# A change to a kernel

A Trainium2 kernel in raw Bass. Each change is traced through the code before it is run; then its result is given, and at the end why.

## The inputs

From the reference program:

~~~python
D_MODEL = 2048
BATCH = 1
SEQ = 256
DEPTH = 2
CHUNK = 64
N_MIXERS = 2
N_A = (DEPTH + N_MIXERS - 1) // N_MIXERS
N_B = DEPTH // N_MIXERS
NORM_EPS = 1e-6
SGU_BLOCK = 128
SGU_WIDTH = 2 * D_MODEL
SGU_GROUPS = 16
SGU_GROUP_DIM = SGU_WIDTH // SGU_GROUPS
MLA_HEADS = 16
Q_LORA_RANK = 448
KV_LORA_RANK = 512
QK_NOPE_DIM = 128
QK_ROPE_DIM = 64
V_HEAD_DIM = 128
MLA_WIDTH = MLA_HEADS * V_HEAD_DIM
ROPE_THETA = 10000.0
Q_BLOCK = 128
DEPTH_2 = 1
HG_HEADS = 8
HG_KDIM = 128
HG_VDIM = 128
HG_QF = HG_HEADS * HG_KDIM
HG_WIDTH = HG_HEADS * HG_VDIM
HG_CHUNK = 64
AT_HEADS = 16
AT_KV_HEADS = 2
AT_HEAD_DIM = 64
AT_GROUP = AT_HEADS // AT_KV_HEADS
AT_WIDTH = AT_HEADS * AT_HEAD_DIM
AT_KV_WIDTH = AT_KV_HEADS * AT_HEAD_DIM
WINDOW = 128
BLOCK = 128
D_FF = 4 * D_MODEL
EPS = 1e-6
SPLIT_SIZES = (HG_QF, HG_QF, HG_WIDTH, HG_WIDTH, AT_WIDTH, AT_KV_WIDTH, AT_KV_WIDTH, D_MODEL, D_MODEL)
D_IN = sum(SPLIT_SIZES)
_drawn_inputs = setup_inputs
def setup_inputs(seed=0):
    out = dict(first_inputs(seed))
    for name, value in second_inputs(seed + 1).items():
        if name != "x":
            out[name + "_2"] = value
    return out
def setup_inputs(seed=0):
    import zlib
    import numpy as np
    out = dict(_drawn_inputs(seed))
    spreads = {}
    factors = {'ada_b': 2.765,
     'sgu_norm_g': 5.411,
     'sgu_b_s': 4.506,
     'mla_q_norm_g': 7.779,
     'mla_kv_norm_g': 3.465,
     'q_norm_2': 3.831,
     'k_norm_2': 5.216,
     'sinks_2': 27.317}
    for name, (base, spread) in spreads.items():
        noise = np.random.default_rng([zlib.crc32(name.encode()), seed]).standard_normal(out[name].shape)
        drawn = base * np.exp(spread * noise) if base else spread * noise
        out[name] = __import__('jax').numpy.asarray(drawn.astype(out[name].dtype))
    for name, factor in factors.items():
        out[name] = (out[name] * factor).astype(out[name].dtype)
    return out
~~~

## The kernel

This version passes the check below. Parts that the changes do not touch are left out, as marked.

~~~python
from collections import namedtuple
from contextlib import ExitStack, contextmanager
import concourse.bass as bass
import numpy as np
from concourse import mybir
ALU = mybir.AluOpType
ACT = mybir.ActivationFunctionType
F32 = mybir.dt.float32
F32R = mybir.dt.float32r
BF16 = mybir.dt.bfloat16
U32 = mybir.dt.uint32
AX = mybir.AxisListType.X
P = 128
T = 2
S = 256
D = 2048
KT = D // P
W2 = 4096
NB = 512
EPS = 1e-6
RAWS = 4
# ... lines 22 to 28 stand in the diff
C_ID, C_TRI, C_ROPE, C_MASK, C_DIST, C_SLOPE, C_SIN, C_EVEN, C_END = 0, 128, 256, 512, 896, 1280, 1296, 1552, 1554
A_C, A_PRE, A_POST, A_MIX, A_FFN, A_KVG, A_ROWS = 0, 16, 48, 80, 96, 112, 116
B_ADA, B_BS, B_QG, B_ROWS = 0, 96, 112, 116
def constants():
    c = np.zeros((P, C_END), np.float32)
# ... lines 34 to 53 left out
    def __init__(self, base=0):
        self.base, self.each, self.turn = base, 0, None
# ... lines 56 to 61 left out
        self.raw, self.chunk, self.acc, self.stg, self.tg, self.ada, self.nrm, self.dv, self.ac, self.po, self.head, self.swa, self.hg, self.sq, self.kept, self.bsq, self.sums, self.read, self.parts = self.by.values()
# ... lines 63 to 72 left out
        c.turn, c.base = None, start[k] + n_turns * c.each
# ... lines 74 to 129 left out
OPENING = opening_chunks()
# ... lines 131 to 200 left out
def build(nc, d, out):
    ctx = ExitStack()
    with ctx:
        def sb(name, shape, dt=F32):
            return ctx.enter_context(nc.sbuf_tensor(name, shape, dt))
        def sem(name):
            return ctx.enter_context(nc.semaphore(name))
        cst = sb("cst", [P, C_END])
        va, vb = sb("va", [P, A_ROWS]), sb("vb", [P, B_ROWS])
# ... lines 210 to 219 left out
        rows = sb("rows", [P, 272])
        ss, var, sd, rstd = (sb(k, [P, T]) for k in ("ss", "var", "sd", "rstd"))
# ... lines 222 to 229 left out
        hi = ctx.enter_context(nc.sbuf_tensor("hi", [P, CHUNKS, CW], F32R, align_bytes=2 * CW))
        lo = ctx.enter_context(nc.sbuf_tensor("lo", [P, CHUNKS, CW], F32R, align_bytes=2 * CW))
        x = sb("x", [P, T, D])
        v = sb("v", [P, T, W2])
        with nc.sbuf_tensor("y", [P, T, D], F32) as y:
# ... lines 235 to 241 left out
        with nc.sbuf_tensor("ws", [P, 16, P], F32) as ws, nc.sbuf_tensor("wt", [P, 16, P], F32) as wt, \
                nc.sbuf_tensor("gain", [P, W2], F32) as gain:
            xt = gain[:, :].rearrange("p (k s) -> p k s", k=KT)
        with ExitStack() as over:
            def ov(name, shape):
                return over.enter_context(nc.sbuf_tensor(name, shape, F32))
# ... lines 248 to 263 left out
        b_hi = ctx.enter_context(nc.sbuf_tensor("b_hi", [P, KT, S], F32R, align_bytes=2 * CW))
        b_lo = ctx.enter_context(nc.sbuf_tensor("b_lo", [P, KT, S], F32R, align_bytes=2 * CW))
# ... lines 266 to 286 left out
        ps = ctx.enter_context(nc.psum_tensor("ps", [P, 8, NB], F32))
# ... lines 288 to 290 left out
        small_landed, x_landed, gain_landed, rows_landed = (sem(k) for k in ("small_landed", "x_landed", "gain_landed", "rows_landed"))
# ... lines 292 to 296 left out
        t_turned, t_kept, t_hi, t_lo = (sem(k) for k in ("t_turned", "t_kept", "t_hi", "t_lo"))
        n_ss, n_var, n_sd, n_rstd, n_out = (sem(k) for k in ("n_ss", "n_var", "n_sd", "n_rstd", "n_out"))
# ... lines 299 to 301 left out
        c_ready, kr_kept = sem("c_ready"), sem("kr_kept")
# ... lines 303 to 327 left out
        def load(sp, n, *parts):
# ... lines 329 to 331 left out
            for place, source, adds in parts:
                sp.dma_start(place(raw[:, k, :]), source).then_inc(landed[k], adds)
# ... lines 334 to 336 left out
        def sp_block(sp, n, w, col, k0=0, slabs=4, ada=None, half=0):
            for g in range(slabs):
                load(sp, n, (whole(), kslab(w, k0 + g, col), LAND))
                if ada is not None and g % 2:
                    load(sp, n, (whole(), kslab(ada[0], 2 * half + g // 2, ada[1]), LAND))
        def sp_pairs(sp, n, w, col, n_turns, k0=0, slabs=4, ada=None):
            for i in range(n_turns):
                for b in range(2):
                    a = None if ada is None else (ada[0], i * NB + ada[1])
                    sp_block(sp, n, w, i * (2 * NB) + (col + b * NB), k0, slabs, a, b)
        @block.sync
        def _(sp):
            n = Counts()
            sp.wait_ge(set_up, 2)
            ra, rb = tf[:, 0, 0:P], tf[:, 0, P:2 * P]
            sp.dma_start(ra[A_C:A_C + 16], d["c"].rearrange("a (r q) -> (a r) q", q=P)).then_inc(first_landed, 16)
            sp.dma_start(cst[:, 0:P], d["constants"][:, 0:P]).then_inc(first_landed, 16)
            small = [
                (ra[A_PRE:A_PRE + 32], d["pre_g"].rearrange("a (r q) -> (a r) q", q=P)),
                (ra[A_POST:A_POST + 32], d["post_g"].rearrange("a (r q) -> (a r) q", q=P)),
                (ra[A_MIX:A_MIX + 16], d["norm_mix_2"].rearrange("a (r q) -> (a r) q", q=P)),
                (ra[A_FFN:A_FFN + 16], d["norm_ffn_2"].rearrange("a (r q) -> (a r) q", q=P)),
# ... lines 359 to 365 stand in the diff
            first_col = lambda j: W2 + j * NB if j < 8 else (j - 8) * NB
            for r, slab in enumerate(OPENING_SLABS):
                if r == 1:
                    for place, source in small:
                        sp.dma_start(place, source).then_inc(small_landed, 16)
                if r == len(OPENING_SLABS) // 2:
                    sp.dma_start(cst[:, P:C_END], d["constants"][:, P:C_END]).then_inc(constants_landed, 16)
                if slab[0] == "w":
                    c0, c1 = OPENING[2 * slab[1]], OPENING[2 * slab[1] + 1]
                    if c0.block == c1.block:
                        rows_w = w.rearrange("(k p) n -> p k n", p=P)[:, 2 * c0.group:2 * c0.group + 4, bass.ds(first_col(c0.block), NB)]
                        load(sp, n, (whole(), rows_w, LAND))
                    else:
                        load(sp, n, *((lambda s, e=e: whole()(s)[:, 2 * e:2 * e + 2, :], kslab(w, c.group, first_col(c.block), NB, 2), LAND // 2)
                                      for e, c in enumerate((c0, c1))))
                elif slab[0] == "a":
                    load(sp, n, *((lambda s, e=e: whole()(s)[:, :, e * S:(e + 1) * S], kslab(ada0, slab[2], e * D + slab[1] * S, S), LAND // 2)
                                  for e in range(2)))
                else:
                    load(sp, n, (whole(), kslab(ada0, slab[1], 8 * NB), LAND))
            wo = d["sgu_w_out"][0]
            for j, (m, col, k0) in enumerate(((w, 2 * W2, 0), (w, D, 0), (w, 2 * W2 + D, 0), (wo, 0, 0), (wo, 0, 4))):
                if j == 1:
                    for b in range(4):
                        for g in range(4):
                            load(sp, n, (whole(), kslab(m, g, col + b * NB), LAND))
                            if g:
                                s = 3 * b + g - 1
                                sums = kslab(ada0, s, 9 * NB) if s < 4 else kslab(ada1, s % 4, (s // 4 - 1) * NB)
                                load(sp, n, (whole(), sums, LAND))
                elif j < 4:
                    sp_pairs(sp, n, m, col, 2, k0=k0, ada=(ada1, (2 * j - 2) * NB) if j else (ada0, 10 * NB))
            for b in range(4):
                for g in range(4):
                    load(sp, n, (whole(), kslab(wo, 4 + g, b * NB), LAND))
                    if g in ((1, 2) if b == 3 else (1, 3)):
                        load(sp, n, (whole(), kslab(ada1, 2 * (b % 2) + (1 if g > 1 else 0), (6 + b // 2) * NB), LAND))
            w = d["mla_w_in"][0]
            for g in range(8):
                if g < 4:
                    load(sp, n, (whole(), kslab(w, g, 448), LAND))
                else:
                    load(sp, n, (lambda s: whole()(s)[:, :, 0:448], kslab(w, g - 4, 0, 448), LAND))
# ... lines 409 to 424 stand in the diff
                col, k0 = i // 2 * 1024, i % 2 * 2
                c0 = 0 if kind == "k" else P
                return [(lambda s, k=k: s[:, e * CW + k * NB:e * CW + (k + 1) * NB].rearrange("p (j n) -> p j n", j=4),
                         ukv[:, k0 + k, col:col + 1024].rearrange("p (j n) -> p j n", n=256)[:, :, c0:c0 + P]) for k in range(2)]
            chunks = head_chunks()
            for r in range(len(chunks) // 2):
                parts = [p for e in range(2) for p in head_parts(*chunks[2 * r + e], e)]
                adds = [LAND - 16 * (len(parts) - 1)] + [16] * (len(parts) - 1)
                load(sp, n, *((place, source, add) for (place, source), add in zip(parts, adds)))
                if r % 2:
                    load(sp, n, (whole(), kslab(ada1, r // 2 % 4, (8 + r // 8) * NB), LAND))
            sp_pairs(sp, n, d["mla_w_out"][0], 0, 2)
            w = d["w_in_2"][0]
            for g in range(2):
                load(sp, n, (whole(8, 256), kslab(w, g, 5120, 256, 8), LAND))
# ... lines 440 to 442 left out
            for half in range(2):
                for i in range(4):
                    for g in range(4):
                        c0 = i * P + half * 512
# ... lines 447 to 453 left out
            for slot, free, kind, c, b, s in FFN_LOADS:
                slab_read(sp, free - RAWS - 1)
                if kind == "last":
                    to, source = whole(), kslab(w_down, 4 * c + int(s[1]), b * NB)
                else:
                    w, k0, col = (w_up, 0, c * D + b * 2 * NB) if kind == "up" else (w_out2 if kind == "out" else w_down, 4 * c, b * 2 * NB)
                    if s in "ab":
                        to, source = whole(2, 2 * NB), kslab(w, 2 * k0 + "ab".index(s), col, 2 * NB, 2)
                    else:
                        to, source = whole(), kslab(w, k0 + 1 + int(s[1]), col + (s[0] == "q") * NB)
                sp.dma_start(to(raw[:, slot, :]), source).then_inc(landed[slot], LAND)
# ... lines 465 to 479 left out
        def hi_planned(act, q):
# ... lines 481 to 485 left out
            nc.scalar.activation(by_rows(hi[:, q % CHUNKS, :]), raw_piece(place), ACT.Copy).then_inc(hi_ready, 1)
# ... lines 487 to 504 left out
        def act_result(act, n, dst, func=ACT.Copy, aset=None, width=NB, normed=False):
# ... lines 506 to 508 left out
            for t in range(T):
# ... lines 510 to 512 left out
                to = stage[:, t, :] if dst is None else dst(t)
                nc.scalar.activation(to, ps[:, 2 * s + t, 0:width], func, scale=rstd[:, t:t + 1] if normed else 1.0).then_inc(acc_free, 1)
# ... lines 515 to 517 left out
        def mla_out(act, h):
            act.wait_ge(m_pv, 1 + h + 1)
            act.wait_ge(m_rcp, h + 1)
            for t in range(T):
                nc.scalar.activation(v[:, t, D + h * P:D + (h + 1) * P], ps[:, 5, t * P:(t + 1) * P], ACT.Copy,
                                     scale=m_rec[:, t:t + 1]).then_inc(m_out, 1)
# ... lines 524 to 548 left out
        def act_pairs_squared(act, n, dst, src, raws=8):
            with turns(act, n, 2, raw=raws, chunk=16, acc=4, stg=0 if dst else 4, bsq=4) as i:
                for b in range(2):
                    cols = bass.ds(i * (2 * NB) + b * NB, NB)
# ... lines 553 to 563 left out
        def act_block_squared(act, n, b):
            cols = slice(b * NB, (b + 1) * NB)
# ... lines 566 to 587 left out
        def act_split(act, n, groups, dst, w=P, scale=None, modulated=False, fresh=False, bank=4):
            for g in range(groups):
                if modulated:
                    n.kept.base += 1
                    act.wait_ge(t_kept, n.kept.base)
                    source = tf[0:w, n.tg.base % 2, :]
                else:
                    act.wait_ge(t_turned, n.tg.base + 1)
                    source = ps[0:w, bank + n.tg.base % 2, :]
                if g == 0 and not fresh:
                    act.wait_ge(chunk_used, n.chunk.base + CHUNKS)
                if scale is None:
                    ins = nc.scalar.activation(dst[0:w, 2 * g:2 * g + 2, :], source.rearrange("p (k s) -> p k s", k=2), ACT.Copy)
                else:
                    for e in range(2):
                        ins = nc.scalar.activation(dst[0:w, 2 * g + e, :], source[:, e * S:(e + 1) * S], ACT.Copy, scale=scale(2 * g + e))
                ins.then_inc(t_hi, 1)
                n.tg.base += 1
# ... lines 606 to 620 left out
        def act_pair(act, n, i, t, p, layer, rounds_only=False):
            act.wait_ge(t_turned, n.tg.base + 1)
            to = slice(t * P, (t + 1) * P)
            for e in range(0 if rounds_only else 2):
# ... lines 625 to 627 left out
                else:
                    if i >= 4 and e == 0:
                        act.wait_ge(t_lo, n.tg.base - 3)
# ... lines 631 to 638 left out
            ins.then_inc(t_hi, 1)
            n.tg.base += 1
        def act_mixed_pair(act, n, up=None, between=None, late=None):
            place = FFN_PLACES[n.chunk.base]
            first = n.chunk.base
            def relu(t, second):
                one = v[:, t, up + second * NB:up + (second + 1) * NB]
                nc.scalar.activation(one, one, ACT.Relu, scale=rstd[:, t:t + 1]).then_inc(up_relu, 1)
# ... lines 647 to 673 left out
        def _(act):
# ... lines 675 to 690 left out
            def modulated(g):
                act.wait_ge(scales, g + 1)
                if g >= 2:
                    act.wait_ge(t_lo, g - 1)
# ... lines 695 to 699 left out
            def scaled(k):
# ... lines 701 to 703 left out
                for t in range(T):
                    piece = v[:, t, g * NB:(g + 1) * NB]
                    nc.scalar.activation(piece, piece, ACT.Identity, bias=nmr[:, t:t + 1], scale=rstd[:, t:t + 1]).then_inc(ln_scaled, 1)
# ... lines 707 to 824 left out
            act_squares(act, n, lambda t: v[:, t, D:D + 448])
# ... lines 826 to 837 left out
            def exped(h):
                act.wait_ge(m_maxed, h + 1)
                for t in range(T):
                    c0, c1 = (0, P) if t == 0 else (P, 3 * P)
                    nc.scalar.activation(m_s[:, c0:c1], m_s[:, c0:c1], ACT.Exp, bias=m_max[:, t:t + 1],
                                         accum_out=m_sum[:, t:t + 1]).then_inc(m_exped, 1)
            def gates_kept(g):
                act_result(act, n, lambda t: v[:, t, g * NB:(g + 1) * NB], ACT.Silu, aset=1)
            act_steps(act, n, 1)
# ... lines 847 to 853 stand in the diff
            act_steps(act, n, 1)
            act.wait_ge(chunk_used, n.chunk.base + CHUNKS)
            query_kept()
            act_steps(act, n, 1)
            for h in range(HEADS):
# ... lines 859 to 944 left out
            def mixed_turn(half, i, first=False, last=False):
                act_steps(act, n, 2)
                act.wait_ge(w_maxed, n.swa.at(1))
                for e in range(2):
                    for t in range(T):
                        c0, c1 = (0, P) if t == 0 else (P, 3 * P)
# ... lines 951 to 976 left out
                nc.scalar.activation(h_e[:, 1, :], h_d[:, 0, :], ACT.Exp, scale=-1.0).then_inc(h_exp, 1)
                nc.scalar.activation(h_e[:, 2, :], h_cum[:, :], ACT.Exp).then_inc(h_exp, 1)
                nc.scalar.activation(h_e[:, 3, :], h_d[:, 1, :], ACT.Exp, scale=-1.0).then_inc(h_exp, 1)
# ... lines 980 to 1003 left out
            def attended(g):
                source = y[:, (g - 4) // 2, 1024 + g % 2 * NB:1024 + (g % 2 + 1) * NB]
                act.wait_ge(w_out, 1 + 8)
                nc.scalar.activation(b_hi[:, 2 * g:2 * g + 2, :], source.rearrange("p (k s) -> p k s", k=2), ACT.Copy).then_inc(t_hi, 1)
# ... lines 1008 to 1010 left out
            gained = lambda g: act_split(act, n, 1, b_hi[:, 2 * g:2 * g + 2, :], fresh=True,
                                         scale=lambda k: va[:, A_FFN + 2 * g + k:A_FFN + 2 * g + k + 1])
# ... lines 1013 to 1065 left out
        def lo_planned(dve, q):
# ... lines 1067 to 1073 left out
            nc.vector.tensor_tensor(by_rows(lo[:, q % CHUNKS, :]), raw_piece(place), by_rows(hi[:, q % CHUNKS, :]).bitcast(F32),
                                    ALU.subtract).then_inc(lo_ready, 1)
            if item in (2, 3, 4):
# ... lines 1077 to 1082 left out
                elif item == 3:
                    dve.wait_ge(w_mixed, made + 2)
                    nc.vector.tensor_tensor(a_at(1), a_at(0), a_at(1), ALU.subtract).then_inc(w_mixed, 1)
                else:
                    nc.vector.tensor_tensor(a_at(0), a_at(0), b_at(1), ALU.add).then_inc(w_mixed, 1)
        def lo_next(dve, n, ahead=AHEAD):
# ... lines 1089 to 1094 left out
            nc.vector.tensor_tensor(lo[:, q % CHUNKS, 0:width], raw[:, r % RAWS, q % 2 * CW:q % 2 * CW + width],
                                    hi[:, q % CHUNKS, 0:width].bitcast(F32), ALU.subtract).then_inc(lo_ready, 1)
# ... lines 1097 to 1102 left out
        def ada_sum(dve, n, a, out=acc, chains=(ps[:, 6, :], acc_b[:, :]), between=None):
# ... lines 1104 to 1108 left out
            for j in range(4):
# ... lines 1110 to 1112 left out
                to = chains[j % 2]
# ... lines 1114 to 1154 left out
        def dve_root(dve, n, width):
            nc.vector.tensor_scalar(var[:, :], ss[:, :], 1.0 / width, EPS, ALU.mult, ALU.add).then_inc(n_var, 1)
            dve.wait_ge(n_sd, n.nrm.base + 1)
            nc.vector.reciprocal(rstd[:, :], sd[:, :]).then_inc(n_rstd, 1)
# ... lines 1159 to 1164 left out
        def blocks_norm(dve, n):
# ... lines 1166 to 1168 left out
            dve_root(dve, n, D)
        def dve_split(dve, n, groups, hi_to, lo_to, w=P, scale=None, bank0=4):
            for g in range(groups):
                dve.wait_ge(t_hi, n.tg.base + 1)
                bank = ps[0:w, bank0 + n.tg.base % 2, :]
                k = 2 * g
                if scale is None:
                    ins = nc.vector.tensor_tensor(lo_to[0:w, k:k + 2, :], bank.rearrange("p (k s) -> p k s", k=2),
                                                  hi_to[0:w, k:k + 2, :].bitcast(F32), ALU.subtract)
                else:
# ... lines 1179 to 1184 stand in the diff
            def rest(g):
                dve.wait_ge(t_hi, g + 1)
                k = 2 * (g - first)
                nc.vector.tensor_tensor(lo_to[:, k:k + 2, :], tf[:, g % 2, :].rearrange("p (k s) -> p k s", k=2),
                                        hi_to[:, k:k + 2, :].bitcast(F32), ALU.subtract).then_inc(t_lo, 1)
            first = n.tg.base
            for g in range(first, first + groups):
                dve.wait_ge(t_turned, g + 1)
                if g >= 2:
                    dve.wait_ge(t_lo, g - 1)
                for e in range(2):
                    k = 2 * (g - first) + e
                    ins = nc.vector.tensor_scalar(tf[:, g % 2, e * S:(e + 1) * S], ps[:, 4 + g % 2, e * S:(e + 1) * S],
                                                  scale(k), shift(k), ALU.mult, ALU.add)
# ... lines 1199 to 1214 left out
        def norm_x(dve, n):
            dve_norm(dve, n, D)
            for t in range(T):
                nc.vector.tensor_scalar(y[:, t, :], x[:, t, :], rstd[:, t:t + 1], None, ALU.mult).then_inc(n_out, 1)
# ... lines 1219 to 1239 left out
        def dve_tile_ss(dve, n, t, squares):
            then(dve, n, nc.vector.tensor_reduce(ss[:, t:t + 1], squares[:, t:t + 1, :], AX, ALU.add))
            nc.vector.tensor_scalar(var[:, t:t + 1], ss[:, t:t + 1], 1.0 / D, EPS, ALU.mult, ALU.add).then_inc(n_var, 1)
        def dve_tile_rstd(dve, n, t):
            dve.wait_ge(n_sd, n.nrm.base + 1)
            nc.vector.reciprocal(rstd[:, t:t + 1], sd[:, t:t + 1]).then_inc(n_rstd, 1)
# ... lines 1246 to 1255 left out
        def dve_x_normal(dve, t, b):
            at = slice(b * NB, (b + 1) * NB)
            nc.vector.tensor_scalar(y[:, t, at], x[:, t, at], rstd[:, t:t + 1], None, ALU.mult).then_inc(n_out, 1)
# ... lines 1259 to 1266 left out
        def dve_pair(dve, n, i, t, p, layer):
            dve.wait_ge(t_hi, n.tg.base + 1)
            to = slice(t * P, (t + 1) * P)
# ... lines 1270 to 1278 left out
            ins.then_inc(t_lo, 1)
            n.tg.base += 1
        def dve_mixed_pair(dve, n, up=None, between=None):
# ... lines 1282 to 1284 left out
            def taken(t, second, bank, other, op):
                if up is None:
                    dve.wait_ge(stage_free, n.stg.at(2 * second + t + 1))
                to = stage[:, t, :] if up is None else v[:, t, up + second * NB:up + (second + 1) * NB]
                nc.vector.tensor_tensor(to, bank, other, op).then_inc(acc_free, 1)
# ... lines 1290 to 1313 left out
        def dve_sums(dve, n, x2):
# ... lines 1315 to 1319 left out
            nc.vector.tensor_tensor(a12, a12, a11, ALU.subtract).then_inc(x_mixed, 1)
        def dve_sums_lo(dve, k, x_set):
            dve.wait_ge(x_mixed_hi, k)
            nc.vector.tensor_tensor(sum_lo[:, x_set, :, :], sums, sum_hi[:, x_set, :, :].bitcast(F32), ALU.subtract).then_inc(x_mixed_lo, 1)
# ... lines 1324 to 1330 left out
        def _(dve):
# ... lines 1332 to 1336 left out
            def first_var():
                n.sq.base += 2
                dve.wait_ge(n_ss, n.sq.base)
                nc.vector.tensor_scalar(var[:, :], ss[:, :], 1.0 / D, EPS, ALU.mult, ALU.add).then_inc(n_var, 1)
            def first_rstd():
                dve.wait_ge(n_sd, n.nrm.base + 1)
                nc.vector.reciprocal(rstd[:, :], sd[:, :]).then_inc(n_rstd, 1)
# ... lines 1344 to 1347 left out
            nc.vector.tensor_copy(vb[:, :], ps[:, 4, P:P + B_ROWS]).then_inc(vec_kept, 1)
# ... lines 1349 to 1352 left out
            def modulated(g):
                k2 = slice(2 * g, 2 * g + 2)
                dve.wait_ge(ada_summed, n.ada.at(1))
                nc.vector.tensor_tensor(shift_scale(mod[:, 0, :], 0, g), ps[:, 7, 0:4].rearrange("p (a c) -> p a c", a=2),
                                        shift_scale(vb, B_ADA, g), ALU.add).then_inc(ada_kept, 1)
# ... lines 1358 to 1361 left out
            def split(g):
                n.kept.base += 1
                dve.wait_ge(t_hi, g + 1)
                nc.vector.tensor_tensor(a_lo[:, 2 * g:2 * g + 2, :], tf[:, g % 2, :].rearrange("p (k s) -> p k s", k=2),
                                        a_hi[:, 2 * g:2 * g + 2, :].bitcast(F32), ALU.subtract).then_inc(t_lo, 1)
# ... lines 1367 to 1376 left out
            def end_of_block(j):
# ... lines 1378 to 1387 left out
                if j == 10:
                    dve.wait_ge(n_sd, n.nrm.base + 1)
                    nc.vector.reciprocal(rstd[:, :], sd[:, :]).then_inc(n_rstd, 1)
                    n.nrm.base += 1
                    dve.wait_ge(n_rstd, n.nrm.base)
                    nc.vector.scalar_tensor_tensor(out=nmr[:, :], in0=agg[:, :].rearrange("p (t k) -> p t k", k=2)[:, :, 0], scalar=-1.0,
                                                   in1=rstd[:, :], op0=ALU.mult, op1=ALU.mult).then_inc(centred, 1)
# ... lines 1395 to 1526 left out
            cq = [v[:, t, D:D + 448] for t in range(T)]
            ckv = [v[:, t, D + 448:D + 960] for t in range(T)]
# ... lines 1529 to 1531 left out
            for t in range(T):
                nc.vector.tensor_scalar(ckv[t], ckv[t], rstd[:, t:t + 1], None, ALU.mult).then_inc(c_ready, 1)
            dve_steps(dve, n, 6)
            dve_split(dve, n, 2, b_hi[:, 4:8, :], b_lo[:, 4:8, :], scale=lambda k: va[:, A_KVG + k:A_KVG + k + 1])
            dve_steps(dve, n, 2)
            n.acc.base += 2
# ... lines 1538 to 1543 stand in the diff
                first, second, sin = slice(0, 64), slice(64, P), slice(C_SIN, C_SIN + S)
                nc.vector.tensor_tensor(m_t, ps[:, bank, c0:c0 + S], cst[:, C_ROPE:C_ROPE + S], ALU.mult)
                nc.vector.tensor_tensor(m_t2[first], ps[second, bank, c0:c0 + S], cst[second, sin], ALU.mult)
                then(dve, n, nc.vector.tensor_tensor(m_t2[second], ps[first, bank, c0:c0 + S], cst[first, sin], ALU.mult))
                nc.vector.tensor_tensor(to, m_t, m_t2, ALU.add).then_inc(signal, 1)
# ... lines 1549 to 1568 left out
                    ada_sum(dve, n, done // 4 % 4 - 1 if done % 16 else 3, acc, (acc_s[:, :], acc_b[:, :]))
            dve.wait_ge(chunk_used, n.chunk.base + CHUNKS)
            dve.wait_ge(constants_landed, 16)
            keys_rotated()
            dve_steps(dve, n, 1)
# ... lines 1574 to 1580 stand in the diff
                    dve.wait_ge(m_qn_kept, 1)
                    rotate(4, S, m_qr, m_roped)
                ada_due()
            for h in range(HEADS):
                last, ends, turns_y = h == HEADS - 1, h % 4 == 3 and h < HEADS - 1, h % 4 == 1 and h > 4
# ... lines 1586 to 1599 left out
                if turns_y:
                    dve_split(dve, n, 1, b_hi[:, place:place + 2, :], b_lo[:, place:place + 2, :], bank0=0)
# ... lines 1602 to 1639 left out
            nc.vector.tensor_tensor(oml, lb, lb, ALU.subtract).then_inc(lb_diff, 1)
# ... lines 1641 to 1753 left out
            def mixed_turn(half, i, first=False, last=False):
# ... lines 1755 to 1771 left out
                for e in range(2):
                    for t in range(T):
                        c0, c1 = (0, P) if t == 0 else (P, 3 * P)
# ... lines 1775 to 1834 left out
            def attended(g):
                source = y[:, (g - 4) // 2, 1024 + g % 2 * NB:1024 + (g % 2 + 1) * NB]
                dve.wait_ge(t_hi, n.tg.base + 1)
                nc.vector.tensor_tensor(b_lo[:, 2 * g:2 * g + 2, :], source.rearrange("p (k s) -> p k s", k=2),
                                        b_hi[:, 2 * g:2 * g + 2, :].bitcast(F32), ALU.subtract).then_inc(t_lo, 1)
                n.tg.base += 1
            mixed = lambda g: dve_split(dve, n, 1, a_hi[:, 2 * g:2 * g + 2, :], a_lo[:, 2 * g:2 * g + 2, :])
            gained = lambda g: dve_split(dve, n, 1, b_hi[:, 2 * g:2 * g + 2, :], b_lo[:, 2 * g:2 * g + 2, :],
                                         scale=lambda k: va[:, A_FFN + 2 * g + k:A_FFN + 2 * g + k + 1])
# ... lines 1844 to 1886 left out
            for t, c0, c1 in ((0, 0, NB), (1, 0, NB // 2), (1, NB // 2, NB)):
# ... lines 1888 to 1892 left out
                nc.vector.tensor_tensor(x[:, t, at], x[:, t, at], ps[:, banks + t, c0:c1], ALU.add).then_inc(x_done, 1)
# ... lines 1894 to 1907 left out
        def _(pool):
# ... lines 1909 to 1967 left out
            def gate(n, layer, cols):
                pool.wait_ge(gate_landed, 16 * (layer + 1))
                pool.wait_ge(block_sq, n.bsq.at(4))
                for t in range(T):
                    tt(y[:, t, cols()], y[:, t, cols()], v[:, 0, cols()], ALU.mult).then_inc(y_gated, 1)
# ... lines 1973 to 1998 left out
            for half in range(2):
                pool.wait_ge(q_kept, (3, 5)[half])
                with turns(pool, n, 4, swa=1, hg=1, po=1, acc=4) as i:
# ... lines 2002 to 2004 left out
                    cols = bass.ds(i * P + half * 512, P)
                    wide = lambda a: a.unsqueeze(1).broadcast_to([P, T, P])
                    pool.wait_ge(h_in, 3 * n.hg.at() + 1)
                    tt(h_f[:, :, :], h_f[:, :, :], wide(oml[:, cols]), ALU.mult).then_inc(po_step, 1)
                    n.po.base += 1
                    pool.wait_ge(po_step, n.po.at())
                    tt(h_f[:, :, :], h_f[:, :, :], wide(lb[:, cols]), ALU.add).then_inc(h_fg, 1)
                    pool.wait_ge(h_fg, n.hg.at(1))
                    tt(h_k[:, :, :], ones[:, :].unsqueeze(1).broadcast_to([P, T, P]), h_f[:, :, :], ALU.subtract).then_inc(h_kf, 1)
                    pool.wait_ge(h_in, 3 * n.hg.at() + 3)
                    tt(h_gate[:, :, :], h_gate[:, :, :], wide(rows[:, 0:P]), ALU.mult).then_inc(h_gn, 1)
# ... lines 2016 to 2039 left out
        def three(out_, x_hi, x_lo, w_hi, w_lo, start, stop, weights_first=False):
            mm = nc.tensor.matmul
            if weights_first:
                mm(out_, w_hi, x_hi, start=start, stop=False)
                mm(out_, w_hi, x_lo, start=False, stop=False)
                return mm(out_, w_lo, x_hi, start=False, stop=stop)
            mm(out_, x_hi, w_hi, start=start, stop=False)
            mm(out_, x_hi, w_lo, start=False, stop=False)
            return mm(out_, x_lo, w_hi, start=False, stop=stop)
# ... lines 2049 to 2138 left out
        def pe_turn(pe, n, groups, src, w=P, modulated=False, wait=True):
            for g in range(groups):
                if g >= 2 and modulated:
                    pe.wait_ge(t_kept, n.kept.base - 1)
                elif g >= 2:
                    pe.wait_ge(t_lo, n.tg.base - 1)
# ... lines 2145 to 2151 left out
            if wait:
                pe.wait_ge(t_lo, n.tg.base)
        def pe_group(pe, n, src, g, sem, count, bank=4):
            pe.wait_ge(sem, count)
            pe.wait_ge(t_lo, n.tg.base - 1)
# ... lines 2157 to 2161 left out
        def pe_blocks_turning(pe, n, x2, src, ready, stays=False):
            for b in range(4):
                def group(e, b=b):
                    g = 2 * b + e
                    pe.wait_ge(stage_free, 2 + ready + 2 * (b + 1))
                    if n.tg.base >= 2:
                        pe.wait_ge(t_lo, n.tg.base - 1)
# ... lines 2169 to 2175 left out
            pe.wait_ge(t_lo, n.tg.base)
# ... lines 2177 to 2214 left out
        def cols(buf, k0=0):
            return lambda t, k: buf[:, t, k0 + k * P:k0 + (k + 1) * P]
        @block.tensor
        def _(pe):
            n = Counts()
            mm = nc.tensor.matmul
# ... lines 2221 to 2227 stand in the diff
            def x_turned(g):
                if g >= 3:
                    pe.wait_ge(xt_kept, g - 2 if g < 5 else g)
                for k in range(2 * g, 2 * g + 2):
                    for t in range(T):
                        ins = nc.tensor.transpose(ps[:, XT_BANKS[g], k % 2 * S + t * P:k % 2 * S + (t + 1) * P], y[:, t, k * P:(k + 1) * P], ident)
                ins.then_inc(t_turned, 1)
            def unread(bank, k):
                for _ in range(k):
                    mm(ps[:, bank, 0:P], ident, ident, start=True, stop=True)
# ... lines 2238 to 2247 left out
            for q, (m, j, h, begins, ends) in enumerate(OPENING):
# ... lines 2249 to 2252 left out
                if h >= seen:
                    seen = h + 1
                    pe.wait_ge(t_lo, seen)
# ... lines 2256 to 2315 left out
            split = lambda i: pe.wait_ge(t_lo, split0 + i + 1)
# ... lines 2317 to 2332 left out
            def latent(count, src, w=P):
                pe.wait_ge(c_ready, count)
                pe.wait_ge(t_lo, n.tg.base)
                pe_turn(pe, n, 2, src, w, wait=False)
# ... lines 2337 to 2346 left out
            def keys(g):
                pe.wait_ge(t_lo, n.tg.base)
# ... lines 2349 to 2351 left out
                for j in range(4):
                    for k in range(4):
                        w = slice(k % 2 * NB + j * P, k % 2 * NB + (j + 1) * P)
                        ins = three(ps[:, j // 2, j % 2 * S:(j % 2 + 1) * S], b_hi[:, 4 + k, :], b_lo[:, 4 + k, :],
                                    hi[:, (c + k // 2) % CHUNKS, w], lo[:, (c + k // 2) % CHUNKS, w], k == 0, k == 3, True)
# ... lines 2357 to 2361 left out
                    pe_chunk(pe, n, B, 0, 4 + 2 * c, 2, NB, c == 0, c == 1)
            def query(h):
                pe.wait_ge(m_qn_kept, h)
                pe.wait_ge(m_roped, (h + 1) // 2)
                pe.wait_ge(lo_ready, n.chunk.at(1))
# ... lines 2367 to 2375 stand in the diff
                if i % 8 == 0:
                    pe.wait_ge(acc_free, n.acc.at(4))
                pe_chunk(pe, n, A, 1, i % 8 * 2, 2, NB, i % 8 == 0, i % 8 == 7)
            def scores(h):
                pe.wait_ge(m_kn_kept, 2 * (h // 4 + 1))
# ... lines 2381 to 2383 left out
                for o, q, k1 in ((ps[:, 6, 0:P], slice(0, P), P), (ps[:, 6, P:3 * P], slice(P, S), S)):
                    mm(o, m_qn[:, q], kn[:, 0:k1], start=True, stop=False)
                    ins = mm(o, m_qr[:, q], kr[:, 0:k1], start=False, stop=True)
# ... lines 2387 to 2392 left out
            def values(h):
                pe.wait_ge(m_ptk, h + 1)
                pe.wait_ge(m_out, 2 + 2 * h)
                pe.wait_ge(m_v_kept, 2 * (h // 4 + 1))
                vh = [m_v[:, t, h % 4 * P:(h % 4 + 1) * P] for t in range(T)]
                mm(ps[:, 5, 0:P], m_pt[:, 0:P], vh[0], start=True, stop=True)
                mm(ps[:, 5, P:2 * P], m_pt[:, P:2 * P], vh[0], start=True, stop=False)
# ... lines 2400 to 2406 stand in the diff
            gates(0)
            pe.wait_ge(kr_kept, 3)
            for h in range(HEADS - 1):
                ends, turns_y = h % 4 == 3, h % 4 == 1 and h > 4
                scores(h)
# ... lines 2412 to 2430 left out
            pe.wait_ge(t_lo, n.tg.base)
# ... lines 2432 to 2434 left out
            def last_turned():
                pe.wait_ge(t_lo, n.tg.base)
# ... lines 2437 to 2449 left out
            split_of = lambda i: pe.wait_ge(t_lo, turned0 + i + 1)
# ... lines 2451 to 2481 left out
            def mixed_turn(half, last=False):
                def w_scores():
                    pe.wait_ge(q_cur, n.hg.at(1))
                    for qs, ks in ((slice(0, P), slice(0, P)), (slice(P, S), slice(0, S))):
                        c0 = qs.start
# ... lines 2487 to 2555 left out
            def heads_split(g):
                pe.wait_ge(t_lo, heads0 + g + 1)
# ... lines 2558 to 2566 left out
            pe_mixed_pair(pe, n, A, 1, 1, {5: lambda: mixed(6), 6: lambda: mixed(7), 8: lambda: pe.wait_ge(t_lo, n.tg.base),
# ... lines 2568 to 2570 left out
            pe_mixed_pair(pe, n, B, 0, 2, {3: lambda: added(6), 5: lambda: added(7),
                                        8: lambda: pe.wait_ge(t_lo, n.tg.base)})
            pe_mixed_pair(pe, n, B, 0, 2)
            ffn = lambda c: lambda t, k: v[:, t, c % 2 * D + k * P:c % 2 * D + (k + 1) * P]
            def hidden(c, ready, g):
                pe.wait_ge(stage_free, 2 + BEFORE_FFN + ready + 2 * (g // 2 + 1))
                pe.wait_ge(t_lo, n.tg.base - 1)
# ... lines 2578 to 2583 left out
            for c, ready in enumerate((0, 8, 24)):
                for p in range(2):
                    pe_mixed_pair(pe, n, B, 0, 2, turning(c, ready, p))
                pe.wait_ge(t_lo, n.tg.base)
                for p in range(2):
                    pe_mixed_pair(pe, n, A, 1, c + 3, turning(3, 40, p) if c == 2 else None)
            pe.wait_ge(t_lo, n.tg.base)
# ... lines 2591 to 2616 left out
~~~

## The check

Each version is built for the chip and then run in the instruction-level simulator with its race detector on. The run must end, and the outputs must be finite and agree with the reference within bounds. A version can fail by a data race, a semaphore race, a deadlock, NaN or inf, wrong values, a read of memory that it has not written, or a refusal by the build. The simulator fills memory that was never written with NaN and refuses most reads of bytes that still belong to an earlier tile.

## Change 1, to the kernel above

~~~diff
--- before.py
+++ after.py
@@ -22,7 +22,7 @@
 CHUNKS = 4
 CW = 1024
 AHEAD = 3
-LAND = 96
+LAND = 224
 MLA_SCALE = (128 + 64) ** -0.5
 NEG = -1e30
 QK_HEADS = ((16, 18), (0, 8), (8, 16))
@@ -359,7 +359,9 @@
                 (ra[A_KVG:A_KVG + 4], d["mla_kv_norm_g"].rearrange("a (r q) -> (a r) q", q=P)),
                 (rb[B_ADA:B_ADA + 96], d["ada_b"].rearrange("a (r q) -> (a r) q", q=P)),
                 (rb[B_BS:B_BS + 16], d["sgu_b_s"].rearrange("a g t -> (a g) t")),
-                (rb[B_QG:B_QG + 4, 0:112], d["mla_q_norm_g"].rearrange("a (r q) -> (a r) q", q=112)),
+                (rb[B_QG:B_QG + 3, :], d["mla_q_norm_g"][:, 0:384].rearrange("a (r q) -> (a r) q", q=P)),
+                (rb[B_QG + 3:B_QG + 4, 0:64], d["mla_q_norm_g"][:, 384:448]),
+                (rb[B_QG + 3:B_QG + 4, 64:P], d["mla_q_norm_g"][:, 384:448]),
             ]
             w = d["sgu_w_in"][0]
             ada0, ada1 = d["ada_w"][0], d["ada_w"][1]
@@ -409,16 +411,24 @@
             wk = w.rearrange("(k p) n -> p k n", p=P)
             load(sp, n, *((lambda s, q=q: whole(16, P)(s)[:, :, q * 32:(q + 1) * 32], wk[:, :, 960 + q // 2 * 32:992 + q // 2 * 32],
                            LAND - 48 if q == 3 else 16) for q in range(4)))
-            uq = d["mla_w_uq"][0].rearrange("(k p) n -> p k n", p=112)
+            uq = d["mla_w_uq"][0]
+            uq_tiles = uq[0:3 * P, :].rearrange("(k p) n -> p k n", p=P)
+            uq_rest = uq[3 * P:448, :]
             ukv = d["mla_w_ukv"][0].rearrange("(k p) n -> p k n", p=P)
             def head_parts(kind, i, e):
                 if kind == "q":
-                    place = lambda c0, c1: lambda s: s[0:112, e * CW:(e + 1) * CW].rearrange("p (k n) -> p k n", k=4)[:, :, c0:c1]
-                    q0 = i * 192
+                    q0, wide = i * 192, P if i % 2 else S
+                    rows = lambda s, p0, p1, k0, k1: s[p0:p1, e * CW + k0 * wide:e * CW + k1 * wide]
+                    def placed(cut, source):
+                        return [(lambda s: cut(rows(s, 0, P, 0, 3).rearrange("p (k n) -> p k n", k=3)), source(uq_tiles))] + [
+                            (lambda s, p=p: cut(rows(s, p, p + 64, 3, 4).rearrange("p (k n) -> p k n", k=1)),
+                             source(uq_rest.rearrange("p (k n) -> p k n", k=1))) for p in (0, 64)]
                     if i % 2:
-                        return [(lambda s: s[0:112, e * CW:e * CW + NB].rearrange("p (k n) -> p k n", k=4), uq[:, :, q0:q0 + P])]
-                    return [(place(c, c + w), uq[:, :, q0 + q:q0 + q + w]) for c, w, q in
-                            ((0, 160, 0), (160, 32, 320), (192, 32, 160), (224, 32, 352))]
+                        return placed(lambda a: a, lambda w: w[:, :, q0:q0 + P])
+                    return placed(lambda a: a[:, :, 0:160], lambda w: w[:, :, q0:q0 + 160]) + placed(
+                        lambda a: a[:, :, 192:224], lambda w: w[:, :, q0 + 160:q0 + 192]) + placed(
+                        lambda a: a[:, :, 160:192], lambda w: w[:, :, q0 + 320:q0 + 352]) + placed(
+                        lambda a: a[:, :, 224:256], lambda w: w[:, :, q0 + 352:q0 + 384])
                 if kind == "z":
                     k0, col = i % 8 * 2, 1024 + i // 8 * NB
                     return [(lambda s: s[:, e * CW:(e + 1) * CW].rearrange("p (k n) -> p k n", k=2), wk[:, k0:k0 + 2, col:col + NB])]
@@ -847,7 +857,7 @@
             act.dma_start(lb, d["lb_logits_2"][0].partition_broadcast(P)).then_inc(rows_landed, 16)
             keys_kept()
             act_steps(act, n, 1)
-            act_split(act, n, 2, b_hi, 112, scale=lambda k: vb[0:112, B_QG + k:B_QG + k + 1], fresh=True)
+            act_split(act, n, 2, b_hi, scale=lambda k: vb[:, B_QG + k:B_QG + k + 1], fresh=True)
             act_steps(act, n, 2)
             act.wait_ge(chunk_used, n.chunk.base + CHUNKS)
             values_kept(0)
@@ -1179,6 +1189,17 @@
                     for e in range(2):
                         ins = nc.vector.scalar_tensor_tensor(out=lo_to[0:w, k + e, :], in0=bank[:, e * S:(e + 1) * S], scalar=scale(k + e),
                                                              in1=hi_to[0:w, k + e, :].bitcast(F32), op0=ALU.mult, op1=ALU.subtract)
+                ins.then_inc(t_lo, 1)
+                n.tg.base += 1
+        def dve_split_query(dve, n):
+            for g in range(2):
+                dve.wait_ge(t_hi, n.tg.base + 1)
+                for e in range(2):
+                    k = 2 * g + e
+                    for rows, to in ((slice(0, 64), b_lo), (slice(64, P), b_hi)) if k == 3 else ((slice(0, P), b_lo),):
+                        ins = nc.vector.scalar_tensor_tensor(out=to[rows, k, :], in0=ps[rows, 4 + n.tg.base % 2, e * S:(e + 1) * S],
+                                                             scalar=vb[rows, B_QG + k:B_QG + k + 1], in1=b_hi[rows, k, :].bitcast(F32),
+                                                             op0=ALU.mult, op1=ALU.subtract)
                 ins.then_inc(t_lo, 1)
                 n.tg.base += 1
         def dve_split_modulated(dve, n, groups, hi_to, lo_to, scale, shift):
@@ -1538,6 +1559,9 @@
             dve_steps(dve, n, 1)
             dve_norm(dve, n, 448)
             for t in range(T):
+                nc.vector.tensor_scalar(v[:, t, D + 448:D + 512], cq[t][:, 384:448], rstd[:, t:t + 1], None, ALU.mult).then_inc(c_ready, 1)
+            dve.wait_ge(c_ready, 4)
+            for t in range(T):
                 nc.vector.tensor_scalar(cq[t], cq[t], rstd[:, t:t + 1], None, ALU.mult).then_inc(c_ready, 1)
             dve_steps(dve, n, 1)
             def rotate(bank, c0, to, signal):
@@ -1574,7 +1598,7 @@
             ada_due()
             dve_steps(dve, n, 1)
             ada_due()
-            dve_split(dve, n, 2, b_hi, b_lo, 112, scale=lambda k: vb[0:112, B_QG + k:B_QG + k + 1])
+            dve_split_query(dve, n)
             for k in range(4):
                 dve_steps(dve, n, 1)
                 if k == 2:
@@ -2221,7 +2245,7 @@
             A, B = (a_hi, a_lo), (b_hi, b_lo)
             pe.wait_ge(first_landed, 32)
             nc.tensor.transpose(ps[:, 3, 0:16], tf[0:16, 0, 0:P], cst[0:16, C_ID:C_ID + 16]).then_inc(vec_turned, 1)
-            pe.wait_ge(small_landed, 128)
+            pe.wait_ge(small_landed, 160)
             nc.tensor.transpose(ps[:, 4, 0:A_ROWS], tf[0:A_ROWS, 0, 0:P], cst[0:A_ROWS, C_ID:C_ID + A_ROWS])
             nc.tensor.transpose(ps[:, 4, P:P + B_ROWS], tf[0:B_ROWS, 0, P:2 * P], cst[0:B_ROWS, C_ID:C_ID + B_ROWS]).then_inc(vec_turned, 1)
             pe.wait_ge(vec_kept, 3)
@@ -2367,9 +2391,12 @@
                 c = n.chunk.base % CHUNKS
                 step = P if h % 2 else S
                 for q, o in ((0, ps[:, 4, 0:S]), (P, ps[:, 4, S:2 * S]))[:step // P]:
-                    for k in range(4):
+                    for k in range(3):
                         w = slice(k * step + q, k * step + q + P)
-                        ins = three(o, b_hi[0:112, k, :], b_lo[0:112, k, :], hi[0:112, c, w], lo[0:112, c, w], k == 0, k == 3, True)
+                        three(o, b_hi[:, k, :], b_lo[:, k, :], hi[:, c, w], lo[:, c, w], k == 0, False, True)
+                    w = slice(3 * step + q, 3 * step + q + P)
+                    mm(o, hi[:, c, w], b_hi[:, 3, :], start=False, stop=False)
+                    ins = mm(o, lo[0:64, c, w], b_hi[0:64, 3, :], start=False, stop=True)
                 ins.then_inc(chunk_used, 1)
                 n.chunk.base += 1
             def gates(i):
@@ -2400,7 +2427,7 @@
                 mm(ps[:, 5, P:2 * P], m_pt[:, 2 * P:3 * P], vh[1], start=False, stop=True).then_inc(m_pv, 1)
             heads_y = lambda g, bank=0: pe_group(pe, n, cols(v, D), g, y_ready, 2 * (g // 2 + 1), bank)
             keys(0)
-            latent(4, lambda t, k: v[:, t, D + 112 * k:D + 112 * (k + 1)], 112)
+            latent(6, cols(v, D))
             all_values(0)
             pe.wait_ge(t_lo, n.tg.base)
             query(0)
~~~

### Trace

**Step 1. The hunks in order.**
- `LAND` goes from 96 to 224. It is the per-slab count on `landed[k]`.
- `small`: one `rb[B_QG...]` DMA becomes three, into rows 112 to 115 of `tf[:, 0, P:2P]`.
- `head_parts`, kind "q": 112-row tiles become three 128-row tiles plus a 64-row tile placed twice, at partitions 0 and 64 of `raw`.
- `act_split` for the query: 128 partitions instead of 112, gain from `vb[:, ...]`.
- New `dve_split_query` writes `b_lo[:, 0:3]`, `b_lo[0:64, 3]` and `b_hi[64:P, 3]`.
- DVE copies into `v[:, t, D+448:D+512]`; `c_ready` gains two increments.
- The `dve_split` call is replaced.
- PE waits `small_landed` at 160.
- `query`: three full tiles, then two matmuls for tile 3.
- `latent(6, cols(v, D))`.

**Step 2. LAND.** Do the increments of every load add up? Even q: four calls of `placed`, three parts each, so 12. Odd q: 3. Kinds k and v: 2; z: 1. The old constant allowed 96/16 = 6 parts, and an even q had 4, so its partner in a load had at most 2. Two even q parts would have made 8 and a negative first increment. The new worst pair is 12+2 = 14: first add 224-208 = 16, then thirteen of 16, total 224. For 12+1: 224-192 = 32, plus 192. `LAND // 2` = 112, a multiple of 16. The rope load adds 16·3+176 = 224. The final value per slot, at roughly 500 to 550 slabs over four slots, is about 30,000. The Trainium skill does not state a semaphore maximum; a 16-bit count would hold this. The waits on `landed` are in lines left out, so whether each is written with `LAND` cannot be read here.

**Step 3. Small vectors.** The old list has pre, post, mix, ffn, kvg, ada_b, b_s and q_g: 8·16 = 128. The new one has 7+3 = 10, so 160, and the PE waits 160. Row 112+k holds g[128k : 128k+128] for k = 0..2. Row 115 holds g[384:448] twice, in columns 0:64 and 64:128. The transpose reads 116 rows, so `vb[p, 115]` is g[384 + p mod 64]. The three destinations are disjoint.
Is the rearrange of `[:, 0:384]` legal? Axis a has size 1 and stride 448, and (a r) merges it with r of count 3 and stride 128. The strides do not chain (384 against 448), yet with size 1 the address set is regular. Whether the builder skips unit axes is not shown, so a small risk of refusal stays.

**Step 4. Weight placement.** For h even, `wide` = 256: tiles 0..2 fill e·CW+0..767, tile 3 fills 768..1023. Cuts: 0:160 from q0, 192:224 from q0+160, 160:192 from q0+320, 224:256 from q0+352, the same map as the removed tuple list. For h odd, `wide` = 128: tile 3 at 384..511. `query` reads `k*step+q` with step 256 or 128, which agrees. Late binding: `cut` is a parameter of each `placed` call, `wide` belongs to each `head_parts` call, and `p=p` is bound, so the deferred lambdas see the right values. Shapes: destination [64,1,160], source `uq_rest` as [64,1,·] cut to [64,1,160]. Rows 384 to 447 are 64 rows, in bounds. The local name `rows` hides the SBUF tensor only inside `head_parts`, which does not use that tensor. Each DMA steps partitions in dim 0 alone.

**Step 5. Overwrite of ckv.** `ckv[t]` is `v[:, t, D+448:D+960]`, and the copy writes D+448:D+512, its first 64 columns. Is anyone still reading them? The PE transposes ckv in the first `latent`. ACT's `act_split` waits `t_turned` for each group before its `t_hi`. DVE's `dve_split(dve, n, 2, b_hi[:, 4:8, :], ...)` waits `t_hi` for both groups and stands before `dve_norm(dve, n, 448)`. So both groups of transposes completed before the copy. DVE's own scaling of ckv was waited on by the PE through `c_ready`, inside the same chain. ACT's squares of ckv preceded its rstd. Keys and values are then built from `b_hi[:, 4:8]`, not from `v`. Closed on printed lines.

**Step 6. Copy before in-place scaling.** The copy reads unscaled `cq[t][:, 384:448]` and multiplies by rstd. Then `dve.wait_ge(c_ready, 4)`: 2 for ckv plus 2 copies. Only then is `cq` scaled in place, so the duplicate carries one factor of rstd, not two. The count ends at 6, and `latent(6, ...)` waits for 6. A PE wait left at 4 would have been early; it is not left. The later writer of these columns, `mla_out` for h = 3 (D+384..D+511), waits `m_pv`, which follows the PE transposes and queries.

**Step 7. Transposes.** `cols(v, D)` gives D+128k..D+128(k+1). For k = 3 that is D+384..D+511, meaning 64 true columns followed by the duplicate. The bank rows 0..127 are all written, and ACT reads 128 rows. No unwritten partition is met.

**Step 8. The split.** Group 0: k = 0, 1, plain. Group 1: k = 2 plain; k = 3 first writes `b_lo[0:64, 3]`, then `b_hi[64:P, 3]` = ps·g − b_hi over the same rows. Is the in-place form safe? Output and in1 are identical element for element, so each element is read before it is replaced. DVE waited `t_hi`, so ACT's write has landed. Is an operand illegal? Only in0 is PSUM. Bank, gain, in1 and output all start at partition 64, one quadrant, so the held/hang rule for two SBUF inputs does not arise. The output is F32R, as `b_hi` and `b_lo` require for the matmul. `t_lo` is raised on the last instruction of each group, once per group, and `n.tg.base` advances by 2, matching ACT. `b_lo[64:P, 3]` stays unwritten here; step 9 checks its readers.

**Step 9. The matmuls.** For k = 0..2, `three(..., k == 0, False, True)`. Then `hi[:, c, w]` with `b_hi[:, 3, :]`: rows 0:64 give w_hi·x_hi, rows 64:128 give w_hi·x_lo, because the weight is duplicated. Then `lo[0:64]` with `b_hi[0:64, 3]` gives w_lo·x_hi, and stop. The three terms match the old sum, each once. `b_lo[:, 3]` is not read. Start is set only at k = 0 and stop only at the end. The 64-row matmul shares its rows with the preceding 128-row one, and matmuls complete in program order per the Trainium skill's tensor-engine page, so this is not the disjoint row-tile collision. `query(0)` stands behind `pe.wait_ge(t_lo, n.tg.base)`, which covers the `b_hi[64:P, 3]` rewrite.

**Step 10. The hi/lo chunk conversion.** The printed lo line takes `raw[:, ...]` over all 128 partitions, so rows 112 to 127 are converted. The planned forms use `hi[:, q % CHUNKS, :]` likewise. The non-planned hi line is left out.

**Step 11. Weighing.** No printed line gives a race, a short count or a wrong term. The riskiest new access is the copy over the first 64 ckv columns; DVE's two `t_hi` waits in `dve_split` close it. What is left is the builder's view of the unit-axis rearrange and unseen uses of `LAND` or `small_landed`. The forecast is a pass.

Verdict before the run: it passes the check (chance of passing: 82 in 100).

### Result

The version passed the check. It also gave the right result on a Trainium2 chip.

## Why change 1 passed

A near version failed with a data race:

~~~text
RaceCondition: Single-core race (core 0)
WRITE(v) without proper synchronization with prior op READ(v) which is DVE instruction #803, but this WRITE is only synchronized with DVE instructions through #802.
Prior Instruction I-7295 : DVE TensorScalarPtr wait:S[n_rstd]>=8 out=[dt.float32@v_set+2496:[[8192, 128], [1, 64]]] in=[dt.float32@v_set+2432:[[8192, 128], [1, 64]], dt.float32@rstd_set:[[2, 128], [1, 1]]] op0=AluOpType.mult reverse0=False op1=AluOpType.bypass reverse1=False apply_transpose=False is_tensor_scalar_addr=False is_scalar_tensor_tensor=False is_tensor_tensor_scan=False negate_second_output=False  update:S[c_ready]++1
[cut]
~~~

From that version to this one:

~~~diff
--- before.py
+++ after.py
@@ -1561,4 +1561,6 @@
             for t in range(T):
                 nc.vector.tensor_scalar(v[:, t, D + 448:D + 512], cq[t][:, 384:448], rstd[:, t:t + 1], None, ALU.mult).then_inc(c_ready, 1)
+            dve.wait_ge(c_ready, 4)
+            for t in range(T):
                 nc.vector.tensor_scalar(cq[t], cq[t], rstd[:, t:t + 1], None, ALU.mult).then_inc(c_ready, 1)
             dve_steps(dve, n, 1)
~~~

The easiest place to break was the in-place scaling of `cq` after its last 64 columns had been copied. The copy reads `cq[t][:, 384:448]` and writes `v[:, t, D + 448:D + 512]`. A later instruction on the same engine rewrites `cq[t]`, including those source columns.

The near version lacked `dve.wait_ge(c_ready, 4)` and kept both instructions in one loop. The printed prior instruction has `in=v_set+2432` and `out=v_set+2496`, which are D+384 and D+448 at t = 0. It is therefore the first copy. The message names a WRITE of v against its READ, synchronised only through #802. The writer is not printed; it is likely the in-place `tensor_scalar` on `cq[0]`.

Here the two ckv scalings and the two copies make `c_ready` 4, so the wait holds until both copies are complete. The rule is from the message: program order on DVE does not order a later write behind an earlier read. Whether the near version would give wrong values on a chip is not run.

The write over the ckv columns is a different risk. The `t_hi` waits in `dve_split` keep it behind the PE transposes.

The trace in hindsight. The forecast was right. Step 6 decided it: it placed the in-place scaling behind `c_ready` 4, the exact line the near version lacks. Step 11 named the copy over the ckv columns as riskiest, while the near run failed at step 6's place. Step 5's "Closed on printed lines" claims too much, since the call of the first `latent` and the squares of ckv are on lines left out.

Recounted: 10·16 = 160, 16 + 13·16 = 224, 2 + 2 + 2 = 6.

Step 2's slab total and its waits on `landed`, step 5's `c_ready` wait of the first `latent` and the squares of ckv, and step 10's hi line rested on left-out lines. The pass settles for this build step 3's unit-axis rearrange, which was accepted, and the completeness of the `LAND` and `small_landed` waits.

To carry over. When a change copies part of a buffer on DVE and the same engine then rewrites the source in place, look for a wait that covers the copy (here on the copy's own semaphore, with a count that includes every earlier increment) or an explicit drain, before the rewrite.
